# A change to a kernel

A Trainium2 kernel in Tile. Each change is traced through the code before it is run; then its result is given, and at the end why.

## The inputs

From the reference program:

~~~python
D_MODEL = 1024
BATCH = 1
SEQ = 512
DEPTH = 1
DEC_BATCH = 8
DEC_SEQ = 8
PAST_LEN = 4096
PAGE_SIZE = 128
D_MIX = D_MODEL
LRU_WIDTH = D_MIX // 2
LRU_HEADS = 8
LRU_HEAD_DIM = LRU_WIDTH // LRU_HEADS
LRU_C = 8.0
CONV_W = 4
POOL_WIDTH = D_MIX - LRU_WIDTH
POOL_WINDOWS = (2, 4, 8, 16)
POOL_GROUPS = len(POOL_WINDOWS)
POOL_GROUP_DIM = POOL_WIDTH // POOL_GROUPS
POOL_MAX = max(POOL_WINDOWS)
D_FF = 2816
MEM_LEN = 256
XA_HEADS = 4
XA_HEAD_DIM = D_MODEL // XA_HEADS
EPS = 1e-6
kernel_name = "hymba_rglru_pool_macaron_memxattn_step"
~~~

The reference program's inputs, by name, type and shape:

~~~text
x_prompt: float32 [1, 512, 1024]
x_sample: float32 [8, 8, 1024]
mem_prompt: float32 [1, 256, 1024]
state_conv: float32 [1, 8, 3, 512]
state_lru: float32 [1, 8, 512]
state_pool: float32 [1, 8, 15, 512]
cache_mem_k: float32 [1, 8, 256, 4, 256]
cache_mem_v: float32 [1, 8, 256, 4, 256]
ffn1_norm: float32 [1, 1024]
ffn1_w_gate: float32 [1, 1024, 2816]
ffn1_w_up: float32 [1, 1024, 2816]
ffn1_w_down: float32 [1, 2816, 1024]
mix_norm: float32 [1, 1024]
w_in: float32 [1, 1024, 1536]
conv_w: float32 [1, 4, 512]
conv_b: float32 [1, 512]
lru_wa: float32 [1, 8, 64, 64]
lru_ba: float32 [1, 512]
lru_wx: float32 [1, 8, 64, 64]
lru_bx: float32 [1, 512]
lru_lambda: float32 [1, 512]
pool_w: float32 [1, 4, 128, 128]
pool_scale: float32 [1, 512]
w_out: float32 [1, 1024, 1024]
xattn_norm: float32 [1, 1024]
mem_norm: float32 [1, 1024]
xattn_wq: float32 [1, 1024, 1024]
xattn_wk: float32 [1, 1024, 1024]
xattn_wv: float32 [1, 1024, 1024]
xattn_wo: float32 [1, 1024, 1024]
ffn2_norm: float32 [1, 1024]
ffn2_w_gate: float32 [1, 1024, 2816]
ffn2_w_up: float32 [1, 1024, 2816]
ffn2_w_down: float32 [1, 2816, 1024]
final_norm: float32 [1024]
~~~

## The kernel

This version passes the check below. Parts that the changes do not touch are left out, as marked.

~~~python
from collections import deque
from contextlib import ExitStack
import concourse.bass as bass
import concourse.tile as tile
from concourse import mybir
from concourse.masks import make_identity
from concourse._compat import with_exitstack
F32 = mybir.dt.float32
F32R = mybir.dt.float32r
AF = mybir.ActivationFunctionType
ALU = mybir.AluOpType
AX = mybir.AxisListType
PSUM = bass.MemoryType.PSUM
P = 128
DC = 8
TP, TS = 512, 64
T = TP + TS
# ... lines 18 to 25 stand in the diff
WRB, WSB = 6, 4
KP = DC // 2
N11, N12, N21, N22, T1, T2, T3 = range(7)
T4 = N12
LC = 4
NB, ST = 8, 8
CW = 4
CS = TP + CW - 1
CE = CS + NB * (ST + CW - 1)
CN = CE - (CW - 1)
LB, PB = 12, 4
PW = 15
PS = TP + PW
PE_ = PS + NB * (ST + PW)
WINS = (2, 4, 8, 16)
ML = 256
XH, HD = 4, 256
# ... lines 43 to 58 left out
def hybrid_step(ctx, tc, a):
    nc = tc.nc
    v, s, te = nc.vector, nc.scalar, nc.tensor
    const = ctx.enter_context(tc.tile_pool(name="const", bufs=1))
    wp = ctx.enter_context(tc.tile_pool(name="wp", bufs=WSB))
    rows = ctx.enter_context(tc.tile_pool(name="rows", bufs=2))
    now, ends = {}, {}
    def begin(name, **kw):
        cm = tc.tile_pool(name=name, reuse_waits="tile", **{"bufs": 1, **kw})
        now[name] = cm.__enter__()
        ends[name] = cm
        return now[name]
# ... lines 71 to 95 left out
    for i, name in enumerate(("g1", "g2")):
# ... lines 97 to 99 left out
    s.activation(rows.tile([P, T], F32, tag="acc", bufs=1, name="table")[:, :1], ones, AF.Sqrt)
    begin("ff", space=PSUM)
    chain, latest = [None], [None]
    def after_(i, j):
        tc.add_manual_dep(i.ins, j.ins.name, mybir.DependencyInfo(
            mybir.DependencyClass.NoSync, mybir.DependencyReason.DATA), reason="order")
    def mm(*args, **kw):
        i = te.matmul(*args, **kw)
        latest[0] = i.ins
        if "ff" in now:
            if chain[0] is not None:
                tc.add_manual_dep(i.ins, chain[0].name, mybir.DependencyInfo(
                    mybir.DependencyClass.NoSync, mybir.DependencyReason.DATA), reason="order")
            chain[0] = i.ins
        return i
    warm = now["ff"].tile([P, 512], F32, tag="u", bufs=2, name="warm")
# ... lines 116 to 124 stand in the diff
    def background(n=1):
        for _ in range(min(n, len(jobs) + len(added))):
            go_ = []
            if len(added) > 1 or not jobs:
                out, more = added.popleft()
                go_.append(nc.gpsimd.dma_start(out, more, accum_op=ALU.add))
            if jobs:
                out, first, more = jobs.popleft()
                go_.append(nc.gpsimd.dma_start(out, first))
                added.append((out, more))
            for i in go_:
                tc.add_manual_dep(i.ins, latest[0].name, mybir.DependencyInfo(
                    mybir.DependencyClass.Sync, mybir.DependencyReason.DATA), reason="pace")
    cast, first = [None], [None]
    def split(hi, lo, src, scale=None):
        if scale is None:
# ... lines 141 to 146 left out
    def panel(dram, n, m, name, behind=None, load_behind=None):
        raw = wp.tile([P, n, m], F32, tag="wr", bufs=WRB, name=f"wr_{name}")
# ... lines 149 to 151 left out
        hi = wp.tile([P, n, m], F32R, tag="wh", name=f"wh_{name}")
        lo = wp.tile([P, n, m], F32R, tag="wl", name=f"wl_{name}")
# ... lines 154 to 157 left out
    def mm3(out, w, xx, first, last):
        (wh, wl), (xh, xl) = w, xx
        steps = ((wh, xh), (wh, xl), (wl, xh))
        for i, (lhs, rhs) in enumerate(steps):
# ... lines 162 to 165 left out
    def project(ps, w, xx, order=range(DC), hs=(0, 1), first=True, last=True):
        order = list(order)
        for i, k in enumerate(order):
            mm3([ps[:, h, :HT] for h in hs], (w[0][:, k, :], w[1][:, k, :]),
                [[t[:, k, h * HT:(h + 1) * HT] for h in hs] for t in xx],
                first and i == 0, last and i == len(order) - 1)
    def operand(name, pool):
        return [pool.tile([P, DC, T], F32R, tag="A", bufs=2, name=f"{name}{i}") for i in "hl"]
# ... lines 174 to 177 left out
            self.acc = rows.tile([P, T], F32, tag="acc", bufs=1, name=f"acc_{name}")
# ... lines 179 to 189 left out
    def square_sum(acc, j, c0=0, c1=T):
# ... lines 191 to 193 left out
            sq = rows.tile([P, T], F32, tag="sq", name="sq")[:, :c1 - c0]
# ... lines 195 to 199 left out
    def row_factor(accs, name, ps, n=T, parts=2):
# ... lines 201 to 204 left out
        for i, o in enumerate(offs):
            for j, part in enumerate(accs):
# ... lines 207 to 216 left out
    def row_factor_wide(acc, name, n=T):
# ... lines 218 to 220 left out
        parts_ = [rows.tile([P, T], F32R, tag="sq", name=f"acc{q}_{name}")[:, :n] for q in "hl"]
        split(*parts_, acc)
        for i in range(2):
            for k, q in enumerate(parts_):
                te.matmul(ps[:, i, :h], lhsT=mean, rhs=q[:, i * h:(i + 1) * h], start=k == 0, stop=k == 1)
        u, y = (rows.tile([P, T], F32, tag="sq", name=f"{q}_{name}")[:, :n] for q in ("var", "t"))
# ... lines 227 to 234 left out
    def spread(q, name, n=T):
        h = n // 2
        pr = bank(f"rs_{name}")
        for i, o in enumerate(blocks(n)):
            te.matmul(pr[:, o // h, o % h:o % h + P], lhsT=q[:, i:i + 1].to_broadcast([P, P]), rhs=ident,
# ... lines 240 to 243 left out
    class HalfNorm(Norm):
        def __init__(self, gain, name, pool, acc=True):
            self.gain, self.name = gain, name
            self.xx = [[pool.tile([P, 2, 7, HT], F32R, tag="S", bufs=4, name=f"{name}{q}{i}") for i in range(2)]
                       for q in "hl"]
            self.acc = rows.tile([P, T], F32, tag="acc", bufs=1, name=f"acc_{name}") if acc else None
# ... lines 250 to 260 left out
            b = halves(rows.tile([P, T], F32, tag="sq", name=f"b_{self.name}{p}"))
# ... lines 262 to 268 left out
            split(hi[:, T1:T3 + 1, :], lo[:, T1:T3 + 1, :], t)
        def last(self, i, t):
            self.last_sum(i, t)
            self.last_split(i, t)
        def last_split(self, i, t):
            hi, lo = (q[i] for q in self.xx)
            split(hi[:, :, T4, :], lo[:, :, T4, :], t)
        def last_sum(self, i, t):
            hi, lo = (q[i] for q in self.xx)
            for k in range(2):
                c2 = 4 * i + 2 * k + 1
                v.scalar_tensor_tensor(out=t[:, k, :], in0=x[:, c2, :HT], scalar=col(self.gain, c2),
                                       in1=f(hi[:, k, T2, :]), op0=ALU.mult, op1=ALU.subtract)
            v.tensor_sub(t, t, f(lo[:, :, T2, :]))
    def product(out, w, n, b, start):
        for k in range(KP):
# ... lines 285 to 291 stand in the diff
        def small_tile(nm_):
            return fp.tile([P, HT], F32, tag="pc", bufs=2, name=nm_)
        def full_tile(nm_):
            return fp.tile([P, T], F32, tag="e", bufs=3, name=nm_)
        def raw_tile(nm_):
            return wp.tile([P, 2, KP, P], F32, tag="wr", bufs=WRB, name=nm_)
        def std(ps, w, ks):
            for k in ks:
                mm3(ps, (w[0][:, k, :], w[1][:, k, :]),
                    [[n.part(q, k // 2, N11 + 2 * (k % 2) + h) for h in range(2)] for q in range(2)],
                    k == 0, k == DC - 1)
        def accumulators(i):
            if (plain - i) % 2:
                return [[single("d", f"{q}{h}") for h in range(2)] for q in ("pg", "pu")]
            return [single("u", f"pg{h}") for h in range(2)], [single(tag, f"pu{tag}") for tag in "ca"]
        def pieces(ps, sb):
            return [(q[:, :HT], sb[:, h * HT:(h + 1) * HT]) for h, q in enumerate(ps)]
# ... lines 309 to 321 left out
        def parts_of(src, nm_):
            w = [wp.tile([P, 2, KP, P], F32R, tag=tag, name=f"{tag}_{nm_}") for tag in ("wh", "wl")]
# ... lines 324 to 327 left out
        def load_11(f, behind=None):
            if f < FFC:
                raws[f] = [raw_tile("r0")]
                i = nc.sync.dma_start(raws[f][0], wgu[f - plain, :, 0:2])
                if behind is not None:
                    after_(i, behind)
        def load_12(f, behind=None):
            if f < FFC:
                raws[f].append(raw_tile("r1"))
                i = nc.sync.dma_start(raws[f][1][:, 0], wgu[f - plain, :, 2])
                if behind is not None:
                    after_(i, behind)
        def sum_eh(f):
            if f < FFC:
                r0, r1 = raws[f]
                i = v.tensor_add(r1[:, 1], r0[:, 0], r0[:, 1])
                if head and f == plain:
                    after_(i, row_done)
                nc.gpsimd.dma_start(r0[:, 0], wgu[f - plain, :, 3], accum_op=ALU.add)
        def load_22(f):
            if f < FFC:
                raw22[f] = wp.tile([P, KP, P], F32, tag="wr", bufs=WRB, name="r22")
                nc.sync.dma_start(raw22[f], wgu[f - plain, :, 3])
        def prepare_e(f):
            if f < FFC:
                W[f] = {}
                W[f]["E"], W[f]["11"] = parts_of(raws[f][0], "e")
        def prepare_g(f):
            if f < FFC:
                r0, r1 = raws[f]
                v.tensor_add(r0[:, 1], r0[:, 1], r0[:, 0])
                v.tensor_add(r0[:, 0], r0[:, 1], r1[:, 0])
                W[f]["G"], W[f]["F"] = parts_of(r0, "g")
        def prepare_h(f):
            if f < FFC:
                W[f]["12"], W[f]["H"] = parts_of(raws.pop(f)[1], "h")
        def prepare_22(f):
            w = [wp.tile([P, KP, P], F32R, tag=tag, name=f"{tag}_22") for tag in ("wh", "wl")]
# ... lines 366 to 378 stand in the diff
            if i < len(panels) and i not in wdown:
# ... lines 380 to 392 stand in the diff
                if k == 0:
# ... lines 394 to 401 stand in the diff
                    for p, q in pieces(pd[j], x[:, j, :]):
                        v.scalar_tensor_tensor(out=q, in0=p, scalar=0.5, in1=q, op0=ALU.mult, op1=ALU.add)
                    after(j)
                elif k == fg - 1:
                    add = rows.tile([P, T], F32, tag="sq", name="add")
                    for p, q in pieces(pd[j], add):
                        s.activation(q, p, AF.Copy, scale=0.5)
                    nc.gpsimd.dma_start(x[:, j, :], add, accum_op=ALU.add)
            steps.extend((step, j, k) for j in range(DC) for k in range(fg))
        def go(m):
            for _ in range(min(m, len(steps))):
                some = steps.popleft()
                for q, *at in some if isinstance(some, list) else [some]:
                    q(*at)
        def hidden(f):
            b = 2 * (f % 2)
            return [q[:, b:b + 2, :].rearrange("p h n -> p (h n)") for q in pairs[f // 2]]
        raw, raw22, pairs, t2 = {}, {}, {}, {}
        def pair(p):
            pairs[p] = [fp.tile([P, 7, HT], F32R, tag=tag, bufs=3, name=f"{tag}{p}") for tag in ("ph", "pl")]
# ... lines 422 to 429 left out
            v.tensor_sub(t2[p], b22, b11)
            v.tensor_sub(b12, b12, b22)
            split(hi[:, T1:T3 + 1:2, :], lo[:, T1:T3 + 1:2, :], t)
            split(hi[:, T2, :], lo[:, T2, :], t2[p])
        def build_b(p):
            (hi, lo), b2 = pairs[p], raw[2 * p + 1]
            b21 = b2[:, :HT]
            split(hi[:, N21:N22 + 1, :], lo[:, N21:N22 + 1, :], halves(b2), -1.0)
            v.tensor_sub(b21, b21, t2[p])
            split(hi[:, T4, :], lo[:, T4, :], b21)
        def build_plain(f):
            if f // 2 not in pairs:
                pair(f // 2)
            split(*hidden(f), raw[f])
        draw, dparts, made, taken = {}, {}, [0], [None]
        td = fp.tile([P, 4, 2, P], F32, name="td")
# ... lines 446 to 452 stand in the diff
                        nc.sync.dma_start(slot(i, k), wq[g, q, :, k])
                else:
                    nc.sync.dma_start(slot(i, 3 * half), dsum[g][q][:, half].rearrange("p (k n) -> p k n", n=P))
                    nc.sync.dma_start(slot(i, 1 + half), wq[g, q, :, 1 + half])
                if half == 0:
# ... lines 458 to 464 stand in the diff
                if k == 3:
                    split(*(q[:, 0] for q in w), draw.pop(i))
                else:
                    if k == 1:
                        v.tensor_add(slot(i, 1), slot(i, 1), slot(i, 0))
                    elif k == 0 and head:
                        v.tensor_add(slot(i, 3), slot(i, 0), slot(i, 1))
                        e = v.tensor_add(slot(i, 0), slot(i, 0), draw[i])
                        if i == 0:
                            after_(e, row_done)
                    j = (i + (0, 1, 3)[k]) % 4
                    if j == 3:
                        names = names[::-1]
                    split(*w, td[:, j:j + 2] if j < 3 else td[:, 0:4:3])
                    if k == 1:
                        v.tensor_add(slot(i, 0), slot(i, 1), slot(i, 2))
                    if k:
                        fetch_pair(i + 1, k - 1)
                for b, nm_ in enumerate(names):
                    dparts[i, nm_] = [q[:, b] for q in w]
                made[0] += 1
        def quick(g):
            ps = {}
            def put(i, nm_, b, out, start):
                w = dparts.pop((i, nm_))
                for k in range(2):
                    for m, (qw, qx) in enumerate(((0, 0), (0, 1), (1, 0))):
# ... lines 492 to 495 left out
            def s11(i):
                ensure(4 * i + 2)
                ps[i] = cols([single("d", q) for q in ("dU", "dC", "dA", "dD")])
                U, C, A, D = ps[i]
                put(i, "11", N11, U, True)
                s.copy(A, U)
            def sE(i):
                U, C, A, D = ps[i]
                put(i, "E", T1, C, True)
                t = halves(rows.tile([P, T], F32, tag="acc", bufs=1, name="add_e"))
                take(t[:, 0, :], C, -1)
                take(t[:, 1, :], C, 1)
                j = 2 * (i % NQ)
                nc.gpsimd.dma_start(x[:, j:j + 2, HT:], t, accum_op=ALU.add)
            def sF(i):
                ensure(4 * i + 3)
                U, C, A, D = ps[i]
                put(i, "F", T2, U, False)
                s.copy(D, U)
            def s12(i):
                U, C, A, D = ps[i]
                put(i, "12", N21, A, False)
                ps[i, 1] = rows.tile([P, T], F32, tag="sq", name="add_1")
                take(ps[i, 1][:, :HT], A, -1)
            def sH(i):
                ensure(4 * i + 4)
                U, C, A, D = ps[i]
                put(i, "H", T3, U, False)
                ps[i, 2] = rows.tile([P, T], F32, tag="sq", name="add_2")
                take(ps[i, 2][:, HT:], U, 1)
            def sG(i):
                ensure(4 * i + 5)
                U, C, A, D = ps[i]
# ... lines 529 to 531 left out
                nc.gpsimd.dma_start(x[:, 2 * (i % NQ), :], t, accum_op=ALU.add)
            def s22(i):
                U, C, A, D = ps[i]
# ... lines 535 to 537 left out
                nc.gpsimd.dma_start(x[:, 2 * (i % NQ) + 1, :], t, accum_op=ALU.add)
            for i in range(g * NQ, (g + 1) * NQ):
                steps.extend([(q, i) for q in qs] for qs in ((s11,), (sE,), (sF,), (s12,), (sH,), (sG, s22)))
        if head:
            xs = [fp.tile([P, DC * P], F32, tag=tag, bufs=3, name=f"xs_{tag}{i}") for i in range(2) for tag in ("ph", "pl")]
        ts = [fp.tile([P, 2, 3, HT], F32, tag=tag, bufs=3, name=f"t_{tag}") for tag in ("ph", "pl")]
        ps0, ps1 = accumulators(0), accumulators(1)
        if head:
            ws = [[wp.tile([P, DC, P], dt, tag=tag, bufs=bufs, name=f"{tag}_0{i}")
                   for tag, dt, bufs in (("wr", F32, WRB), ("wh", F32R, WSB), ("wl", F32R, WSB))] for i in range(2)]
# ... lines 548 to 563 left out
        w1 = panel(wstd[1, 1], DC, P, "s") if head else None
        if not head:
            load_11(plain)
            load_12(plain)
# ... lines 568 to 570 left out
        if head:
            u, y, q = (rows.tile([P, 8], F32, tag=f"rf{i}", bufs=1, name=f"rf{i}_{n.name}")[:, :5] for i in range(3))
            ms = rows.tile([P, T], F32, tag="acc", bufs=1, name=f"ms_{n.name}")[:, :5]
# ... lines 574 to 586 left out
        else:
            q = row_factor([n.acc], n.name, free[2], parts=3)
            sum_eh(plain)
            for i in range(2):
                n.last_sum(i, ts[i][:, :, 0, :])
            moves = [(i, 0, P, o) for i, o in enumerate(blocks(T, 3))]
        std(cols(ps1[0]), w, range(4, DC))
        w = w1 or panel(wstd[1, 1], DC, P, "s")
        mid = 3 if head else 4
        std(cols(ps1[1]), w, range(mid))
        for i, c0, m, o in moves:
# ... lines 598 to 605 left out
        if head:
# ... lines 607 to 609 left out
            load_11(plain, squares_in)
            load_12(plain, squares_in)
            sum_eh(plain)
            std(cols(ps2[0]), w, range(DC))
            load_22(plain)
            std_out(1, *ps1)
            n.sums(3, ts[1][:, 1])
            w = panel(wstd[2, 1], DC, P, "s")
            prepare_e(plain)
            std(cols(ps2[1]), w, range(DC))
            load_11(plain + 1)
            load_12(plain + 1)
            std_out(2, *ps2)
            prepare_g(plain)
        else:
            load_22(plain)
            prepare_e(plain)
            load_11(plain + 1)
            load_12(plain + 1)
            std_out(1, *ps1)
        load_22(plain + 1)
        fetch_pair(0, 0)
# ... lines 632 to 645 stand in the diff
                build_plain(f)
            elif f % 2:
                build_plain(f - 1)
                build_plain(f)
        for f in range(plain, FFC):
            w = W[f]
            U, C, A = (single(tag, f"p{tag}")[:, :HT] for tag in "uca")
            product(U, w["11"], n, N11, True)
            out_[0] = s.copy(A, U)
            if f == plain:
                if not head:
                    prepare_g(f)
                load_11(f + 2)
            if f == FFC - 5:
                fetch(0)
            fill()
            product(C, w["E"], n, T1, True)
            e1 = small_tile("e1")
            out_[0] = s.copy(e1, C)
            prepare_h(f)
            load_12(f + 2)
            if f == plain:
                sum_eh(f + 1)
            if f == 3:
                build_a(0)
                build_b(0)
            fill()
            if before:
# ... lines 674 to 684 stand in the diff
            out_[0] = s.copy(u2, U)
            prepare_22(f)
            load_22(f + 2)
            fill()
            product(C, w["G"], n, N22, False)
            g = full_tile("g")
            v.tensor_add(g[:, HT:], C, u2)
            v.tensor_mul(g[:, HT:], g[:, HT:], r[:, HT:])
            sum_eh(f + 2)
            fill()
            if f == plain:
                (n.last if head else n.last_split)(0, ts[0][:, :, 0, :])
            product(A, w["12"], n, N21, False)
            v.tensor_mul(g[:, :HT], A, r[:, :HT])
            silu = s.activation(g, g, AF.Silu, scale=-1.0)
            v.tensor_mul(g, g, r)
            fill()
            if taken[0] is not None:
                after_(silu, taken[0])
            product(U, w["H"], n, T3, False)
            v.tensor_add(e1, U, e1)
            v.tensor_mul(g[:, HT:], e1, g[:, HT:])
            if f == plain:
                (n.last if head else n.last_split)(1, ts[1][:, :, 0, :])
# ... lines 709 to 715 stand in the diff
            fill()
            first[0] = None
            before = w, U, g
        if not head:
# ... lines 720 to 732 stand in the diff
        for j in range(DC):
            first[0] = ready if j > 1 else None
            make(gi * DC + j, tp if j > 1 else None)
        i = s.activation(rows.tile([P, T], F32, tag="acc", bufs=1, name="table")[:, :1], ones, AF.Sqrt)
        after_(i, cast[0])
        ws = [wdown[gi * DC + j] for j in range(DC)]
        acc = rows.tile([P, T], F32, tag="acc", bufs=1, name="acc_f")
        pds = {}
        def factors(c0, c1, q):
            pr = single("d", "rs")[:, :c1 - c0]
            for i, o in enumerate(blocks(c1 - c0, 1)):
                mm(pr[:, o:o + P], lhsT=q[:, i:i + 1].to_broadcast([P, P]), rhs=ident, start=True, stop=True)
            return pr
        def finish(engine, queue, c0, c1, j0, j1, rr):
            y = x[:, j0:j1, c0:c1]
            engine.tensor_tensor(out=y, in0=y, in1=rr.unsqueeze(1).to_broadcast([P, j1 - j0, c1 - c0]), op=ALU.mult)
            queue.dma_start(a["o_y"][:, j0:j1, c0:c1], y)
        for c0, c1 in TAIL:
            late = []
            for j in range(DC):
                if c0 or j > 1:
                    parts = [(j, range(fg))]
                else:
                    parts = [] if j else [(0, range(fg - 1)), (1, range(fg - 1)), (0, (fg - 1,)), (1, (fg - 1,))]
                for i, ks in parts:
                    if i not in pds or c0 != pds[i][1]:
                        pds[i] = (single("u" if i % 2 else "d", "pd"), c0)
                    for k in ks:
                        mm3([pds[i][0][:, :c1 - c0]], [q[:, k, :] for q in ws[i]],
                            [[q[:, c0:c1]] for q in hidden(g0 + k)], k == 0, k == fg - 1)
                pd = pds[j][0]
                po = pd[:, :c1 - c0]
# ... lines 765 to 768 left out
                else:
                    sq = rows.tile([P, T], F32, tag="sq", name="sq")[:, :c1 - c0]
# ... lines 771 to 773 left out
                    else:
                        late.append(sq)
                if not c0 or j < 5:
                    s.activation(y, y, AF.Copy, scale=col("gf", j))
                if c0 and j == 1:
                    q = row_factor(before_, "f0", single("c", "rf"), c0, parts=1)
# ... lines 780 to 785 left out
                    finish(v, nc.sync, 0, c0, 2 * j - 8, 2 * j - 6, pr)
            before_ = [acc[:, c0:c1], *late]
        q = row_factor(before_, "f1", single("a", "rf"), c1 - c0, parts=1)
        for j in range(5, DC):
            s.activation(x[:, j, c0:c1], x[:, j, c0:c1], AF.Copy, scale=col("gf", j))
        pr = factors(c0, c1, q)
        rb = tp.tile([P, c1 - c0], F32, name="rb_1")
        for i in range(3):
            finish(v, nc.sync, c0, c1, 2 * i, 2 * i + 2, pr)
            if i == 0:
                s.copy(rb, pr)
                finish(nc.gpsimd, nc.scalar, c0, c1, 6, 8, rb)
    n1 = HalfNorm("g1", "n1", begin("s1", side="right"), acc=False)
    def to_mixer():
        nonlocal nm
        end("s1")
# ... lines 802 to 808 stand in the diff
    mp = begin("mix")
    if True:
        small = mp.tile([P, NSMALL], F32, name="small")
        yy = operand("y", now["r2"])
        st = mp.tile([P, NSTATE], F32, name="st")
        nc.sync.dma_start(st, a["states"])
        st_conv = st[:, 0:96].rearrange("p (c b k) -> p c b k", c=LC, b=NB)
        st_lru = st[:, 96:128].rearrange("p (c b) -> p c b", c=LC)
        st_pool = st[:, 128:].rearrange("p (c b k) -> p c b k", c=LC, b=NB)
        gwh = mp.tile([P, 3 * LC, P], F32R, name="gwh")
        gwl = mp.tile([P, 3 * LC, P], F32R, name="gwl")
        for c0, c1 in ((0, 2 * LC), (2 * LC, 3 * LC)):
            gw = wp.tile([P, c1 - c0, P], F32, tag="wr", bufs=WRB, name="gw")
            nc.sync.dma_start(gw, a["gw"][:, c0:c1, :])
            split(gwh[:, c0:c1, :], gwl[:, c0:c1, :], gw)
        def tiny(name):
# ... lines 825 to 928 left out
        def pool_delta(c):
            e, win = es[c], WINS[c]
            cur, n = e, 1
            while n < win:
# ... lines 933 to 937 left out
            d = rows.tile([P, T], F32, tag="sq", name=f"pd{c}")
# ... lines 939 to 1002 left out
    xp = begin("xa")
    if True:
        def xtemp(n, name):
            return xp.tile([P, n], F32, tag="q", bufs=3, name=name)
        mem = xp.tile([P, DC, ML], F32, tag="B8", bufs=3, name="mem")
        nc.sync.dma_start(mem, a["memT"])
        macc = xp.tile([P, ML], F32, name="macc")
        def mem_square(j):
            if j == 0:
                s.activation(macc, mem[:, j, :], AF.Square)
            else:
                sq = rows.tile([P, ML], F32, tag="sq", name="msq")
# ... lines 1015 to 1017 left out
        for j in range(DC):
# ... lines 1019 to 1029 left out
            if j == 5:
                mq = row_factor([macc], "mem", wos[j][0][:, 1, :], ML)
            if j == 6:
                mr = spread(mq, "mem", ML)
                mh, ml = (xp.tile([P, DC, ML], F32R, tag="B8", bufs=3, name=f"m{q}") for q in "hl")
# ... lines 1035 to 1041 left out
        kk = xp.tile([P, 2, DC, ML], F32R, name="kk")
        qs = {}
        def query(j):
            qs[j] = bank(f"q{j}")
            project(qs[j], panel(a["wq"][j], DC, P, "q"), nx.xx)
        def query_out(j):
            q = xtemp(T, f"q{j}")
            v.tensor_mul(halves(q), qs[j][:, :, :HT], halves(r))
            split(qq[0][:, j, :TP], qq[1][:, j, :TP], q[:, :TP])
            h = j // 2
            v.tensor_copy(z[:, :, j, h * ST:(h + 1) * ST], q[:, TP:].rearrange("p (b k) -> p b k", k=ST))
        def mem_k(j):
            w = panel(a["wk"][j], DC, P, "k")
            ps = bank(f"k{j}")
            for k in range(DC):
                mm3([ps[:, 0, :ML]], (w[0][:, k, :], w[1][:, k, :]), [[mh[:, k, :]], [ml[:, k, :]]],
                    k == 0, k == DC - 1)
            split(kk[:, 0, j, :], kk[:, 1, j, :], ps[:, 0, :ML])
            o = xtemp(ML, f"ko{j}")
# ... lines 1061 to 1073 stand in the diff
                r = nx.rstd_wide()
        sps = bank("ss")
# ... lines 1076 to 1083 stand in the diff
        c0 = 8 * ML
        pst = at[:, c0:c0 + 2 * ML].rearrange("p (g n) -> p g n", n=ML)
        pss = at[:, c0 + 2 * ML:c0 + 4 * ML].rearrange("p (g m n) -> p g m n", g=2, m=2)
        so = [at[:, c0 + (4 + i) * HD:c0 + (5 + i) * HD] for i in range(4)]
        def mem_v(h):
            ps = bank(f"v{h}")
            for half in range(2):
                w = panel(a["wv"][h, :, half * 4:half * 4 + 4, :], 4, HD, "v")
                for k in range(4):
                    kd = half * 4 + k
                    for m in range(2):
                        ms = slice(m * P, (m + 1) * P)
                        steps = ((mh, 0), (mh, 1), (ml, 0))
                        for i, (lhs, wi) in enumerate(steps):
                            te.matmul(ps[:, m, :HD], lhsT=lhs[:, kd, ms], rhs=w[wi][:, k, :],
                                      start=kd == 0 and i == 0, stop=kd == DC - 1 and i == 2)
            hs_ = slice(h * HD, (h + 1) * HD)
# ... lines 1101 to 1114 left out
        def prompt_scores(h):
            ps = bank(f"s{h}")
            pv = ps.rearrange("p a (b n) -> p (a b) n", n=ML)
# ... lines 1118 to 1125 left out
        def prompt_turn(h):
            pt = prob[h % 2]
            tp = bank(f"t{h}")
            for m in range(2):
                for t in range(4):
                    te.transpose(tp[:, m, t * P:(t + 1) * P], pt[:, t, m * P:(m + 1) * P], ident)
# ... lines 1132 to 1145 left out
        def sample_turn():
            tp = bank("st")
            for g in range(2):
                for m in range(2):
                    te.transpose(tp[:, g, m * P:(m + 1) * P], pst[:, g, m * P:(m + 1) * P], ident)
            v.tensor_copy(pss, tp[:, :, :2 * P].rearrange("p g (m n) -> p g m n", m=2))
        def sample_values(b):
            g, q = divmod(b, 4)
            ps = bank(f"sv{b}")
            for m in range(2):
                t = wp.tile([P, XH * HD], F32, tag=("wh", "wl")[m], name=f"cv{b}{m}")
                nc.sync.dma_start(t, a["cv"][b, m])
                for h in range(XH):
                    te.matmul(ps[h * 32:(h + 1) * 32, 0, :HD], lhsT=pss[:, g, m, q * 32:(q + 1) * 32],
                              rhs=t[:, h * HD:(h + 1) * HD], start=m == 0, stop=m == 1)
            s.copy(so[b % 4], ps[:, 0, :HD])
        def sample_back(b):
            for e in range(2):
                te.transpose(ot[:, e, (b % 4) * P:(b % 4 + 1) * P], so[b % 4][:, e * P:(e + 1) * P], ident)
        def sample_out(g):
            for e in range(2):
                for hl in range(XH):
                    src = ot[:, e, :].rearrange("p (b n) -> p b n", b=4)[:, :, hl * 40:hl * 40 + ST]
                    c0 = TP + g * 4 * ST
                    dst = [q[:, 2 * hl + e, c0:c0 + 4 * ST].rearrange("p (b k) -> p b k", k=ST) for q in qq]
                    split(dst[0], dst[1], src)
        wos = [None] * DC
        def ahead(j):
            wos[j] = wos[j] or (bank(f"xo{j}"), panel(a["wo"][j], DC, P, "x"))
        def out(j, ks, hs, first, last):
# ... lines 1176 to 1182 stand in the diff
        sample_turn()
        prompt_turn(0)
        copy()
        sample_values(0)
        for h in range(1, XH):
            sample_values(2 * h - 1)
            prompt_values(h - 1)
            if h == 2:
                ot = bank("ot0")
                for b in range(4):
                    sample_back(b)
                sample_out(0)
            prompt_scores(h)
            sample_values(2 * h)
            if h < XH - 1:
                copy = mem_v(h + 1)
# ... lines 1199 to 1213 left out
        n2 = HalfNorm("g2", "n2", begin("s2"))
        for j in range(DC):
            if j < 2:
                out(j, range(6), (1,), True, False)
                out(j, range(6, 8), (0, 1), False, True)
            else:
                out(j, range(8), (0, 1), True, True)
            if j < DC - 1:
                ahead(j + 1)
            ps = wos[j][0]
            v.tensor_add(halves(x[:, j, :]), ps[:, :, :HT], halves(x[:, j, :]))
            n2.add(j)
            if j % 2:
                n2.sums(j // 2, now["r1"].tile([P, 3, HT], F32, tag="A", bufs=2, name=f"t_n2{j}"))
    assert not jobs and not added
    end("r2", "r1", "ps")
    begin("ff", space=PSUM)
# ... lines 1231 to 1237 stand in the diff
    "o_small": (P, NSMALL),
    "o_k": (P, DC, ML),
    "o_v": (P, 2, XH * HD),
}
def _inputs(i):
    import numpy as np
    def panels(w, m=P):
        k, n = w.shape
        return w.reshape(k // P, P, n // m, m).transpose(2, 1, 0, 3)
    def chunks(w):
        w = w.reshape(*w.shape[:-1], -1, P)
        return np.moveaxis(w, (-1, -2), (0, 1))
    def flat(w):
        return w.reshape(P, -1)
    i = {k: np.asarray(q) for k, q in i.items()}
    l0 = {k: q[0] for k, q in i.items() if not k.startswith(("x_", "mem_prompt", "final"))}
    out = {}
    xs = np.concatenate([i["x_prompt"][0], i["x_sample"].reshape(TS, DC * P)], axis=0)
# ... lines 1256 to 1259 left out
    out["consts"] = np.concatenate(
        [flat(chunks(q)) for q in (l0["ffn1_norm"], l0["mix_norm"], l0["xattn_norm"], l0["ffn2_norm"],
                                   i["final_norm"], l0["mem_norm"])]
        + [flat(chunks(l0["conv_w"]).transpose(0, 2, 1))]
        + [flat(chunks(l0[q])) for q in ("conv_b", "lru_ba", "lru_bx", "lru_lambda", "pool_scale")]
        + [inv], axis=1)
    out["states"] = np.concatenate(
        [flat(chunks(l0["state_conv"])), flat(chunks(l0["state_lru"])), flat(chunks(l0["state_pool"]))], axis=1)
    def diag(w):
        o = np.zeros((LC, P, P), w.dtype)
        for c in range(LC):
            for k in range(2):
                o[c, k * 64:(k + 1) * 64, k * 64:(k + 1) * 64] = w[2 * c + k]
        return o
    gw = np.concatenate([diag(l0["lru_wa"]), diag(l0["lru_wx"]), l0["pool_w"]], axis=0)
    out["gw"] = gw.transpose(1, 0, 2)
    for n in (1, 2):
        gu = np.stack([panels(l0[f"ffn{n}_w_{q}"]) for q in ("gate", "up")], axis=1)
        m = STD[n - 1]
        out[f"f{n}_s"] = gu[:m]
# ... lines 1280 to 1290 stand in the diff
    out["wk"] = panels(l0["xattn_wk"])
    out["wv"] = panels(l0["xattn_wv"], HD)
    out["wo"] = panels(l0["xattn_wo"])
    ck = l0["cache_mem_k"].reshape(2, 4, ML, DC, P)
    out["ck"] = ck.transpose(0, 3, 4, 1, 2)
    out["cv"] = l0["cache_mem_v"].reshape(NB, 2, P, XH * HD)
    return {k: np.ascontiguousarray(q) for k, q in out.items()}
def _outputs(o):
    import numpy as np
    y = o["o_y"].transpose(2, 1, 0).reshape(T, DC * P)
    sm = o["o_small"]
    def rows_(lo, n, lead):
        q = sm[:, lo:lo + n].reshape(P, LC, *lead)
        return np.moveaxis(q, (0, 1), (-1, -2)).reshape(*lead, LC * P)
    k = o["o_k"].transpose(2, 1, 0).reshape(1, 1, ML, XH, HD)
    vv = o["o_v"].transpose(1, 0, 2).reshape(1, 1, ML, XH, HD)
    return (
        y[:TP].reshape(1, TP, DC * P), y[TP:].reshape(NB, ST, DC * P),
# ... lines 1309 to 1326 left out
~~~

## The check

Each version is built for the chip and then run in the instruction-level simulator with its race detector on. The run must end, and the outputs must be finite and agree with the reference within bounds. A version can fail by a data race, a semaphore race, a deadlock, NaN or inf, wrong values, a read of memory that it has not written, or a refusal by the build. The simulator fills memory that was never written with NaN and refuses most reads of bytes that still belong to an earlier tile. Tile gives a tile its slot at its first write; tiles of one tag take their slots in the order in which the code first writes them, while other ready work may be reordered; a deadlock over slots is found when the kernel is built.

## Change 1, to the kernel above

~~~diff
--- before.py
+++ after.py
@@ -18,8 +18,8 @@
 HT = T // 2
 FFC = 22
 STD = (3, 2)
-FASTS = (5, 4)
-PLAINS = ((20, 2),), ((16, 2), (18, 4))
+FAST = 4
+PLAIN = (16, 2), (18, 4)
 NQ = DC // 2
 TAIL = ((0, 320), (320, T))
 WARM = 6
@@ -116,9 +116,9 @@
     for _ in range(WARM):
         mm(warm[:, :P], lhsT=ident, rhs=ident, start=True, stop=True)
     scratch = ctx.enter_context(tc.tile_pool(name="scratch", bufs=1, space=bass.MemoryType.DRAM))
-    dsum = [scratch.tile([NQ, P, 2, 2 * P], F32, name=f"dsum{i}") for i in range(FASTS[1])]
+    dsum = [scratch.tile([NQ, P, 2, 2 * P], F32, name=f"dsum{i}") for i in range(FAST)]
     jobs = deque()
-    for i in range(FASTS[1] * NQ):
+    for i in range(FAST * NQ):
         w = a["f2_d"][i // NQ, i % NQ].rearrange("p b k n -> p b (k n)")
         jobs.append((dsum[i // NQ][i % NQ], w[:, 0:2, :], w[:, 3:4, :].to_broadcast([P, 2, 2 * P])))
     added = deque()
@@ -285,7 +285,7 @@
             for i, (qw, qx) in enumerate(((0, 0), (0, 1), (1, 0))):
                 mm(out, lhsT=w(qw, k), rhs=n.part(qx, k, b), start=start and k == 0 and i == 0,
                    stop=k == KP - 1 and i == 2, skip_group_check=True)
-    def ffn(name, n, fp, turn, plain, fast, ends_plain, head=False):
+    def ffn(name, n, fp, turn, plain, head=False):
         wstd, wgu, wq, wd = (a[f"{name}_{q}"] for q in ("s", "gu", "d", "dp"))
         def single(tag, nm_):
             return now["ff"].tile([P, 512], F32, tag=tag, bufs={"u": 2, "d": 4}.get(tag, 1), name=nm_)
@@ -366,13 +366,13 @@
             split(*w, raw22.pop(f))
             W[f]["22"] = lambda q, k: w[q][:, k, :]
         steps = deque()
-        panels = [(gi, j) for gi in range(len(ends_plain)) for j in range(DC)]
+        panels = [(gi, j) for gi in range(len(PLAIN)) for j in range(DC)]
         fetched, wdown = {}, {}
         def fetch(i):
             if i < len(panels) and i not in fetched:
                 gi, j = panels[i]
-                c0, fg = ends_plain[gi]
-                c0 -= ends_plain[0][0]
+                c0, fg = PLAIN[gi]
+                c0 -= PLAIN[0][0]
                 fetched[i] = wp.tile([P, fg, P], F32, tag="wr", bufs=WRB, name=f"wr_d{j}")
                 nc.sync.dma_start(fetched[i], wd[j, :, c0:c0 + fg, :])
         def make(i, pool=None):
@@ -380,13 +380,13 @@
                 fetch(i)
                 gi, j = panels[i]
                 if pool is None:
-                    w = [fp.tile([P, ends_plain[gi][1], P], F32R, tag=tag, bufs=3, name=f"{tag}{j}") for tag in ("dh", "dl")]
+                    w = [fp.tile([P, PLAIN[gi][1], P], F32R, tag=tag, bufs=3, name=f"{tag}{j}") for tag in ("dh", "dl")]
                 else:
-                    w = [pool.tile([P, ends_plain[gi][1], P], F32R, name=f"t{q}{j}") for q in "hl"]
+                    w = [pool.tile([P, PLAIN[gi][1], P], F32R, name=f"t{q}{j}") for q in "hl"]
                 split(*w, fetched[i])
                 wdown[i] = w
         def down(gi, after=None):
-            c0, fg = ends_plain[gi]
+            c0, fg = PLAIN[gi]
             pd = {}
             def step(j, k):
                 i = gi * DC + j
@@ -394,8 +394,7 @@
                     make(i)
                     make(i + 1)
                     fetch(i + 2)
-                    tags = ("uu", "ca")[j % 2] if after else "dd"
-                    pd[j] = [single(tag, f"pd{h}") for h, tag in enumerate(tags)]
+                    pd[j] = [single("d", f"pd{h}") for h in range(2)]
                 mm3(cols(pd[j]), [q[:, k, :] for q in wdown[i]],
                     [[q[:, h * HT:(h + 1) * HT] for h in range(2)] for q in hidden(c0 + k)], k == 0, k == fg - 1)
                 if k == fg - 1 and after:
@@ -446,7 +445,7 @@
         def slot(i, k):
             return td[:, (i + k) % 4]
         def fetch_pair(i, half):
-            if i < fast * NQ:
+            if i < FAST * NQ:
                 g, q = divmod(i, NQ)
                 if head:
                     for k in range(2 * half, 2 + half):
@@ -458,7 +457,7 @@
                     t = draw[i] = fp.tile([P, 2, P], F32, tag="t2", bufs=2, name=f"t2{i}")
                     nc.sync.dma_start(t, wq[g, q, :, 3 * head])
         def ensure(n):
-            while made[0] < min(n, 4 * fast * NQ):
+            while made[0] < min(n, 4 * FAST * NQ):
                 i, k = divmod(made[0], 4)
                 w = [fp.tile([P, 2, 2, P], F32R, tag=tag, bufs=3, name=f"{tag}{i}{k}") for tag in ("dh", "dl")]
                 names = (("E", "11"), ("F", "12"), ("H", "G"), ("22",))[k]
@@ -632,14 +631,14 @@
         fetch_pair(0, 1)
         before = None
         def fill():
-            go(1 + (head and f == FFC - 1))
+            go(1)
         def finish_chunk(c):
             w, U, g = c
             product(U, w["22"], n, T4, False)
             v.tensor_mul(g[:, :HT], U, g[:, :HT])
         def build(f):
             p = f // 2
-            if p < 2 * fast:
+            if p < 2 * FAST:
                 if f % 2:
                     build_b(p)
             elif 2 * p + 2 == FFC:
@@ -674,11 +673,11 @@
                 finish_chunk(before)
                 raw[f - 1] = before[2]
                 build(f - 1)
-            if len(ends_plain) > 1 and f == ends_plain[1][0]:
+            if f == PLAIN[1][0]:
                 down(0)
             prepare_e(f + 1)
             fill()
-            if f in range(4, 4 * fast + 1, 4):
+            if f in range(4, 4 * FAST + 1, 4):
                 quick(f // 4 - 1)
             product(U, w["F"], n, T2, False)
             u2 = small_tile("u2")
@@ -709,7 +708,7 @@
             prepare_g(f + 1)
             load_11(f + 3)
             raw[f] = g
-            if f % 2 and f < 4 * fast:
+            if f % 2 and f < 4 * FAST:
                 build_a(f // 2)
             if f == 3:
                 ensure(2)
@@ -720,13 +719,13 @@
             fill()
         finish_chunk(before)
         build(FFC - 1)
-        gi = len(ends_plain) - 1
+        gi = len(PLAIN) - 1
         after = turn()
         if after:
             down(gi, after)
             go(len(steps))
             return
-        g0, fg = ends_plain[gi]
+        g0, fg = PLAIN[gi]
         tp = now["tail"]
         go(len(steps))
         ready = cast[0]
@@ -802,7 +801,7 @@
         nm = Norm("gm", "nm", begin("r1", side="right"))
         return nm.add
     nm = None
-    ffn("f1", n1, begin("f1"), to_mixer, STD[0], FASTS[0], PLAINS[0], head=True)
+    ffn("f1", n1, begin("f1"), to_mixer, STD[0], head=True)
     end("f1", "ff")
     begin("ps", space=PSUM)
     begin("r2", side="right")
@@ -1061,13 +1060,14 @@
             s.copy(o, ps[:, 0, :ML])
             nc.scalar.dma_start(a["o_k"][:, j, :], o)
             return ps
-        def sample_scores(j):
-            for g in range(2):
-                t = wp.tile([P, 4, ML], F32, tag=("wh", "wl")[g], name=f"ck{g}{j}")
-                nc.sync.dma_start(t, a["ck"][g, j])
-                for b in range(4):
-                    te.matmul(sps[b * 32:(b + 1) * 32, g, :ML], lhsT=z[:, 4 * g + b, j, :], rhs=t[:, b, :],
-                              start=j == 0, stop=j == DC - 1)
+        def sample_scores(*js):
+            for j in js:
+                for g in range(2):
+                    t = wp.tile([P, 4, ML], F32, tag=("wh", "wl")[g], name=f"ck{g}{j}")
+                    nc.sync.dma_start(t, a["ck"][g, j])
+                    for b in range(4):
+                        te.matmul(sps[b * 32:(b + 1) * 32, g, :ML], lhsT=z[:, 4 * g + b, j, :], rhs=t[:, b, :],
+                                      start=j == 0, stop=j == DC - 1)
         for j in range(DC):
             mem_k(j)
             if j == 2:
@@ -1076,8 +1076,8 @@
         for j in range(DC):
             query(j)
             query_out(j)
-            if j:
-                sample_scores(j - 1)
+            if j and j % 2 == 0:
+                sample_scores(j - 2, j - 1)
         vv = now["r1"].tile([P, 2, 2, XH * HD], F32R, tag="A", bufs=2, name="vv")
         at = now["r1"].tile([P, DC * T], F32, tag="A", bufs=2, name="at")
         prob = [at[:, i * 4 * ML:(i + 1) * 4 * ML].rearrange("p (t n) -> p t n", n=ML) for i in range(2)]
@@ -1176,7 +1176,7 @@
             ahead(j)
             project(*wos[j], qq, ks, hs, first, last)
         mem_v(0)()
-        sample_scores(DC - 1)
+        sample_scores(DC - 2, DC - 1)
         softmax(pst, sps[:, :, :ML], 2, "s")
         prompt_scores(0)
         copy = mem_v(1)
@@ -1231,7 +1231,7 @@
     def to_tail():
         end("s2")
         begin("tail")
-    ffn("f2", n2, begin("f2", side="right"), to_tail, STD[1], FASTS[1], PLAINS[1])
+    ffn("f2", n2, begin("f2", side="right"), to_tail, STD[1])
     end("f2", "tail", "ff")
 _OUTS = {
     "o_y": (P, DC, T),
@@ -1280,11 +1280,10 @@
         gu = gu[m:].reshape(FFC - m, 2, P, KP, 2, P).transpose(0, 2, 1, 4, 3, 5)
         out[f"f{n}_gu"] = gu.reshape(FFC - m, P, 4, KP, P)[:, :, [2, 0, 1, 3]]
         order = [2, 0, 1, 3] if n == 1 else [3, 0, 1, 2]
-        fast = FASTS[n - 1]
-        wd, c = panels(l0[f"ffn{n}_w_down"]), 4 * fast
+        wd, c = panels(l0[f"ffn{n}_w_down"]), 4 * FAST
         out[f"f{n}_dp"] = wd[:, :, c:]
-        wd = wd[:, :, :c].reshape(NQ, 2, P, fast, 2, 2, P).transpose(3, 0, 2, 1, 5, 4, 6)
-        out[f"f{n}_d"] = wd.reshape(fast, NQ, P, 4, 2, P)[:, :, :, order]
+        wd = wd[:, :, :c].reshape(NQ, 2, P, FAST, 2, 2, P).transpose(3, 0, 2, 1, 5, 4, 6)
+        out[f"f{n}_d"] = wd.reshape(FAST, NQ, P, 4, 2, P)[:, :, :, order]
     out["w_in"] = panels(l0["w_in"])
     out["w_out"] = panels(l0["w_out"])
     out["wq"] = panels(l0["xattn_wq"])
~~~

### Trace

**Step 1. The hunks in order.**
- Constants: `FASTS`/`PLAINS` become `FAST = 4`, `PLAIN = (16, 2), (18, 4)`. f1 moves from fast 5 and one plain group to fast 4 and two; f2 had these values.
- `dsum` and `jobs`: the bound is still 4.
- `ffn` signature; `panels`, `fetch`, `make`, `down` read `PLAIN`. These touch tags `wr`, `dh`, `dl`.
- `down`: PSUM tags `"uu"`/`"ca"` become `"d"` (4 slots).
- `fetch_pair`, `ensure`, `build`, the `quick` range and the `build_a` bound use `FAST`.
- `fill`: `go(1)` always; f1 at f = 21 formerly did 2.
- The condition for `down(0)` and the last group index `gi`.
- `sample_scores(*js)`: called in pairs; tags `wh`, `wl`, PSUM `sps`, operand `z`.
- Host packing: `f1_d` and `f1_dp` are cut at chunk 16.

**Step 2. Names.** Does a printed line still use a removed name? The printed uses of `fast`, `FASTS`, `ends_plain` and `PLAINS` are all in the diff, among them `fetch_pair`, `ensure`, `build`, the three tests in the loop, the `gi`/`g0` lines and both `ffn` calls. Parts left out are declared untouched. The parameter `plain` stays and is distinct from `PLAIN`.

**Step 3. Host layout against device indices.** With `c = 16`, `f1_dp` is [8, 128, 6, 128]. `fetch` takes `c0 -= PLAIN[0][0]`: group 0 reads columns 0:2, group 1 reads 2:6. `f1_d` has leading size 4, and `fetch_pair` stops at `i < FAST * NQ` = 16, so g ≤ 3. `order` for f1 still has four blocks, matching `3 * head`. The hidden chunks agree: `quick(0..3)` covers 0–15, `down(0)` uses `hidden(16..17)`, `down(1)` uses `hidden(18..21)`. All 22 are counted once.

**Step 4. Step counts in f1.** Each f has seven `fill()` calls. `quick` appends 4 × 6 = 24 entries at f = 4, 8, 12, 16, after the third fill. Between two of these lie 28 fills, so each quick drains. `quick(3)`: 4 fills remain at f = 16, 7 at 17 and 2 at 18 before `down(0)`, so 13 have run and 11 remain. `down(0)` adds 16, total 27. Remaining fills: 5 at f = 18, then 7 each for 19, 20, 21, giving 26. f1 skips `if not head: fill()`, so one entry, (j = 7, k = 1) of group 0, is left.

Is that entry lost or run wrongly? `down(gi, after)` appends behind it and `go(len(steps))` runs both. The leftover has its own closure with `after=None`, so it takes the `elif` branch and adds to `x[:, 7, :]` by DMA. It uses `rows`, `fp` and `ff`, none ended by `to_mixer`, which ends only `s1`. The norm's last use is `finish_chunk(before)`, ahead of `turn()`. Group 1 at j = 7 then reads `x[:, 7, :]`, and Tile tracks that overlap.

**Step 5. Hidden pairs (`ph`, `pl`, 3 slots).** Does pair 9 find a slot before it is needed? `build(17)` at f = 18 makes pair 8 in pair 5's place; `quick(2)`, its last reader, drained before f = 16. `build(19)` at f = 20 makes pair 9 in pair 6's slot. `quick(3)` needed 11 fills after `down(0)` was appended, and f = 18 and 19 give 12, so its readers precede. `build(20)` goes through `2 * p + 2 == FFC` and makes pair 10 in pair 7's slot, also drained. Pair 8 is read by the leftover step, but no pair 11 exists to displace it.

`raw[f]` (`e`, 3 slots): raw 16 and 17 are held until `build(17)`, which comes before g of 18 is written.

**Step 6. The `wr` ring (6 slots), with `fetch(0)` early in f1.** At the start of f = 17 the live tiles are r0 of 18 and 19, r1 of 17 and 18, r22 of 17 and 18: six. `fetch(0)` must wait for `prepare_h(17)`. Can that wait on the fetch? `prepare_h(17)` reads data loaded earlier, so no. The shift then passes down: `load_12(19)` takes what `prepare_22(17)` frees, `load_22(19)` takes r0(18) after `prepare_g(18)`, `load_11(20)` takes r1(18), `load_12(20)` takes r22(18), which is freed before `sum_eh(20)` needs that load. Next `load_22(20)` takes r0(19), `load_11(21)` takes r1(19), `load_12(21)` takes r22(19), again ahead of `sum_eh(21)`. `load_22(21)` takes r0(20) at the end of f = 19. `make(0)` is the twelfth step after the append, so it falls on the seventh fill of f = 19, after all these loads. Every wait points at earlier code or an independent cast. No cycle forms.

**Step 7. `dh`/`dl` (3 slots).** `ensure` is capped at 64 parts; the last is made by `sH` of i = 15. `make(0)`, `make(1)` follow. At j = 7 of group 0 `make(8)` crosses into group 1 with shape [P, 4, P], 2048 bytes, equal to [P, 2, 2, P]. At group 1 j = 0, `make(9)` takes a third slot beside 7 and 8, then (j = 1) `make(10)` takes 7's, whose reader is the leftover step, already issued. No SBUF tag grows.

**Step 8. PSUM.** `pd[j]` takes two `d` slots of four. The last quick's four tiles end with `sG`/`s22`, before `down(0)`. j = 6 and 7 can coexist; group 1 j = 0 waits for j = 6 to be evacuated by ScalarE into `add`, which depends on nothing later. Then VectorE evacuates. Each tile is one bank and 288 columns are written before being read, so there is neither sharing nor stale data; `k == 0` starts each group, and within a bank only one group is open.

**Step 9. `sample_scores` coverage.** The loop: j = 2 gives (0, 1), j = 4 gives (2, 3), j = 6 gives (4, 5); the later call gives (6, 7). All eight run in order, so `start=j == 0` is first and `stop` last. At j = 2, `query_out(0..2)` has written `z` slices 0 and 1. For (6, 7), `query_out(7)` has run. `z`'s allocation is left out, but its last reader, j = 7, already sat after `mem_v(0)`, so its required lifetime is unchanged.

The start flag: the Trainium skill's PSUM page states that it clears bits over bank × 32-partition quadrants. Each (b, g) owns `b * 32:(b + 1) * 32` and its own g, so no start clears another open group if g selects a bank, as `[:, g, :ML]` on a `bank` tile suggests; `bank` is left out.

**Step 10. Slots there.** One call takes two `wh` and two `wl` tiles of four each; their readers follow at once on TensorE, and a query panel's pair is read before. `sps` is now first written after q2 instead of q1; q0 to q2 are evacuated by `query_out` independently of `sps`. `mem_v(0)()` completes its copy before the last scores. `softmax(pst, sps…)` still follows j = 7.

**Step 11. Weighing.** No fault was found. The riskiest new access is the leftover accumulate into `x[:, 7, :]`, followed by the group 1 update of the same row; the tracked dependency in the `scalar_tensor_tensor` on `x[:, j, :]` closes it, together with `go(len(steps))`. Remaining doubt lies in lines left out (`bank`, `split`, `take`) and in slot waits. The version is expected to pass.

Verdict before the run: it passes the check (chance of passing: 90 in 100).

### Result

The version passed the check. It also gave the right result on a Trainium2 chip.

## Why change 1 passed

A near version deadlocked:

~~~text
DeadlockException: Deadlock detected!
Tile add_e_4919 (needed by I-4920, InstActivation from kernel.py::495) is waiting for a slot of tag 'acc' of pool 'rows' (bufs=1); all of that tag's slots are held by acc_nm_4703.
Tile sq_5005 (needed by I-5006, InstActivation from kernel.py::195) is waiting for a slot of tag 'sq' (without tag= or offset=, a tile's tag is its name) of pool 'rows' (bufs=2); all of that tag's slots are held by add_1_4967, add_2_4979.
Tile u2_5533 (needed by I-5534, InstMemset from kernel.py::882) is waiting for a slot of tag 'u' of pool 'mix' (bufs=2); all of that tag's slots are held by u0_5292, u1_5365.
[cut]
~~~

From that version to this one (the hunks that bear on the fault; 16 others are left out):

~~~diff
--- before.py
+++ after.py
@@ -19,6 +19,6 @@
 FFC = 22
 STD = (3, 2)
-FASTS = (5, 4)
-PLAINS = ((20, 2),), ((16, 2), (18, 4))
+FAST = 4
+PLAIN = (16, 2), (18, 4)
 NQ = DC // 2
 TAIL = ((0, 320), (320, T))
@@ -633,6 +632,5 @@
         before = None
         def fill():
-            go(1 + late[0])
-        late = [0]
+            go(1)
         def finish_chunk(c):
             w, U, g = c
@@ -677,9 +674,9 @@
                 raw[f - 1] = before[2]
                 build(f - 1)
-            if len(ends_plain) > 1 and f == ends_plain[1][0]:
+            if f == PLAIN[1][0]:
                 down(0)
             prepare_e(f + 1)
             fill()
-            if f in range(4, 4 * fast + 1, 4):
+            if f in range(4, 4 * FAST + 1, 4):
                 quick(f // 4 - 1)
             product(U, w["F"], n, T2, False)
@@ -723,19 +720,11 @@
         finish_chunk(before)
         build(FFC - 1)
-        gi = len(ends_plain) - 1
+        gi = len(PLAIN) - 1
         after = turn()
         if after:
-            quick_ = list(steps)
-            steps.clear()
             down(gi, after)
-            plain_ = [steps[2 * j:2 * j + 2] if False else [steps[2 * j], steps[2 * j + 1]] for j in range(DC)]
-            steps.clear()
-            steps.extend(quick_[:4])
-            for j, some in enumerate(plain_):
-                steps.extend(some)
-                steps.extend(quick_[4 + 2 * j:6 + 2 * j])
             go(len(steps))
             return
-        g0, fg = ends_plain[gi]
+        g0, fg = PLAIN[gi]
         tp = now["tail"]
         go(len(steps))
~~~

Two tiles share tag `acc` of `rows` (bufs=1): `add_e` in `sE`, and `acc_nm`, made when `turn()` builds `Norm("gm", "nm", ...)`. That one slot is the easy break. A tile gets its slot at its first write, so every `sE` must come before the first `after(j)`, which starts writing `acc_nm`.

Here `quick(3)`, appended at f = 16, drains ahead of the entries of `down(0)`. The 26 fills left after `down(0)` is appended at f = 18 serve 27 entries, so one entry remains at `turn()`: the last one of `down(0)`, which uses `add` (tag `sq`). `down(gi, after)` appends behind it and `go(len(steps))` runs the queue in order.

The near version had `FASTS = (5, 4)`, and no printed line moves its `late[0]` from 0. With that value, of the 24 entries of its last `quick`, 11 ran before `turn()` and 13 stayed. `steps.extend(quick_[4 + 2 * j:6 + 2 * j])` wove them between `plain_` entries. So `acc_nm` was written after j = 0, and the `sE` for the last i came after j = 2. The message says so: `add_e_4919` waits for `acc`, held by `acc_nm_4703`. The later waits on `sq` likely follow from it.

The passing kernel before the change left six `quick` entries, `sE` included, but ran them all ahead of the entries that `down(gi, after)` appends. The rule comes from the check's text and the message.

The trace in hindsight. Step 4 decided it: 13 fills run before `down(0)`, 27 entries then meet 26 fills, and the single leftover is a plain `down(0)` entry in front of group 1; all of this recounts. The slot chains in steps 5 to 8 stand.

The trace never tested tag `acc`, the near version's fault. Step 4's count and queue order close it, but no step said so, and step 11 named `x[:, 7, :]` as the riskiest place instead. Steps 9 and 10 rested on the left-out `bank` and on where `z` is allocated, step 11 on `split` and `take`; the simulator pass settles these for the check, and the separate chip run gave the right result.

To carry over. When queued steps are drained or interleaved around the creation of a longer-lived tile, list the bufs=1 tags those steps share with it, and check that each step using such a tag comes before that tile's first write.
